# A change to a kernel

A Trainium2 kernel in raw Bass. Each change is traced through the code before it is run; then its result is given, and at the end why.

## The inputs

From the reference program:

~~~python
D_MODEL = 1024
BATCH = 1
SEQ = 256
DEPTH = 1
CHUNK = 64
ATT_HEADS = 8
HEAD_DIM = 64
ATT_WIDTH = ATT_HEADS * HEAD_DIM
LRU_WIDTH = D_MODEL - ATT_WIDTH
LRU_BLOCKS = 8
LRU_BLOCK_DIM = LRU_WIDTH // LRU_BLOCKS
CONV_WIDTH = 4
LRU_C = 8.0
Q_BLOCK = 128
N_GROUPS = 4
EXPERTS_PER_GROUP = 8
TOP_K_INNER = 2
D_EXPERT = 256
RMS_EPS = 1e-6
IN_SIZES = (ATT_WIDTH, ATT_WIDTH, ATT_WIDTH, ATT_HEADS, LRU_WIDTH, LRU_WIDTH)
IN_COLS = sum(IN_SIZES)
DEPTH_2 = 4
N_MIXERS = 3
D_FF = 2816
NORM_EPS = 1e-6
HALF_STEP = 0.5
ML_HEADS = 4
ML_DQK = D_MODEL // 8
ML_DV = D_MODEL // 4
ML_CHUNK = 64
ML_CONV = 4
ML_GATE_CAP = 15.0
ML_IN = 2 * ML_HEADS * ML_DQK + 2 * ML_HEADS * ML_DV + 2 * ML_HEADS
RW_HEAD = 64
RW_HEADS = D_MODEL // RW_HEAD
RW_LORA_W = 64
RW_LORA_A = 64
RW_LORA_G = 128
RW_LN_EPS = 64e-5
RT_HEADS = 4
RT_DK = D_MODEL // RT_HEADS
RT_DV = 2 * RT_DK
RT_CHUNK = 128
RT_ROPE_BASE = 10000.0
RT_IN = 2 * RT_HEADS * RT_DK + 2 * RT_HEADS * RT_DV
F32 = jnp.float32
def setup_inputs(seed=0):
    out = dict(first_inputs(seed))
    for name, value in second_inputs(seed + 1).items():
        if name != "x":
            out[name + "_2"] = value
    return out
def setup_inputs(seed=0):
    import zlib
    import numpy as np
    out = dict(_drawn_inputs(seed))
    spreads = {}
    factors = {'b_a': 8.0, 'b_x': 4.278, 'b_group': 2.821}
    for name, (base, spread) in spreads.items():
        noise = np.random.default_rng([zlib.crc32(name.encode()), seed]).standard_normal(out[name].shape)
        drawn = base * np.exp(spread * noise) if base else spread * noise
        out[name] = jnp.asarray(drawn.astype(out[name].dtype))
    for name, factor in factors.items():
        out[name] = (out[name] * factor).astype(out[name].dtype)
    return out
~~~

## The kernel

This version passes the check below. Parts that the changes do not touch are left out, as marked.

~~~python
from contextlib import ExitStack
import concourse.bass as bass
import numpy as np
from concourse import mybir
F32, F32R, I32 = mybir.dt.float32, mybir.dt.float32r, mybir.dt.int32
ACT, ALU = mybir.ActivationFunctionType, mybir.AluOpType
AX = mybir.AxisListType.X
P, T, D = 128, 256, 1024
KT, TT = D // P, T // P
RING, BANKS = 3, 4
PW = 256
EPS = 1e-6
# ... lines 13 to 16 left out
GROUPS, PER_GROUP = 4, 8
EXPERTS = GROUPS * PER_GROUP
# ... lines 19 to 22 left out
RW_HEADS, RW_N, RW_CHUNK = 16, 64, 64
# ... lines 24 to 31 left out
VEC_TILES = -(-VEC_ROWS // P)
# ... lines 33 to 90 left out
        self.hidden = 0
        self.end = "load"
# ... lines 93 to 99 left out
        if self.end in ("plain", "norm"):
# ... lines 101 to 106 left out
        self.end = "ready"
# ... lines 108 to 111 left out
    def ends(self, kind, times=1.0, home=0):
        self.end, self.times, self.late, self.home = kind, times, [self.p - 2, self.p - 1], home
# ... lines 114 to 121 left out
def block_kernel(nc, d, out, consts, decays):
    ctx = ExitStack()
    with ctx:
        def sem(name):
            return ctx.enter_context(nc.semaphore(name))
# ... lines 127 to 133 left out
        X = sb("X", [P, TT, D])
        act_at = top[0]
        act_both = sb("act_both", [P, KT, 2 * T], F32R)
        act_hi, act_lo = act_both[:, :, 0:T], act_both[:, :, T:2 * T]
        mix_hi = sb("mix_hi", [P, KT, T], F32R)
        mix_lo = sb("mix_lo", [P, KT, T], F32R)
        raw = sb("raw", [P, RING, KT * PW])
        w_hi = sb("w_hi", [P, RING, KT * PW], F32R)
        w_lo = sb("w_lo", [P, RING, KT * PW], F32R)
        gain_offset = [top[0]]
        gain = sb("gain", [P, D])
        vecs = sb("vecs", [P, VEC_TILES * P])
# ... lines 146 to 159 left out
        scratch = sb("scratch", [P, TT, D])
        silu_out = sb("silu_out", [P, 2, 2 * T])
        gated = sb("gated", [P, 2, 2 * T])
# ... lines 163 to 179 left out
        bank = [ctx.enter_context(nc.psum_tensor(f"bank{i}", [P, 512], F32)) for i in range(BANKS)]
        acc = [ctx.enter_context(nc.psum_tensor(f"acc{i}", [P, 512], F32)) for i in range(BANKS)]
        raw_loaded = [sem(f"raw_loaded{i}") for i in range(RING)]
        hi_made = sem("hi_made")
        lo_made = sem("lo_made")
        tensor_done = sem("tensor_done")
        evacuated = [sem(f"evacuated{i}") for i in range(BANKS)]
# ... lines 187 to 206 left out
        hi_done = sem("hi_done")
        hidden_ready = sem("hidden_ready")
        weighted = sem("weighted")
# ... lines 210 to 225 left out
        def C(name, rows=P):
            a, n = CON[name]
            return con[0:rows, a:a + n]
# ... lines 229 to 231 left out
        ident = C("ident")
# ... lines 233 to 239 left out
        def col_view(slot, cols=PW, rows=P):
            return raw[0:rows, slot, 0:KT * cols].rearrange("p (k c) -> p k c", c=cols)
        def row_view(slot, rows=P, tiles=2):
            return raw[0:rows, slot, 0:tiles * D].rearrange("p (k c) -> p k c", c=D)
        def act_split(act, slot, loads, used, size=KT * PW, rows=P):
# ... lines 245 to 248 left out
        def dve_split(dve, p, slot, size=KT * PW, rows=P):
# ... lines 250 to 263 left out
        def pe_result_free(pe, n):
            if n >= BANKS:
                pe.wait_ge(evacuated[n % BANKS], n // BANKS)
        def wait_evacuated(eng, n):
            eng.wait_ge(evacuated[n % BANKS], n // BANKS + 1)
        def split_product(pe, dst, l_hi, l_lo, r_hi, r_lo, start, stop):
            pe.matmul(dst, l_hi, r_hi, start=start, stop=False)
            pe.matmul(dst, l_hi, r_lo, start=False, stop=False)
            return pe.matmul(dst, l_lo, r_hi, start=False, stop=stop)
        def pe_columns_T(pe, b, slot, hi=act_hi, lo=act_lo, wait=None):
# ... lines 274 to 282 left out
            def product(k, low):
                w = slice(k * PW + m * P, k * PW + m * P + P)
                if low:
                    return pe.matmul(bank[b][:, 0:T], w_lo[:, slot, w], act_hi[:, k, :], start=False, stop=False)
                return pe.matmul(bank[b][:, :], w_hi[:, slot, w], act_both[:, k, :], start=k == 0, stop=k == KT - 1)
# ... lines 288 to 292 left out
        def pe_columns_tok(pe, b, slot, hi=act_hi, lo=act_lo):
# ... lines 294 to 299 left out
        def pe_narrow_half(pe, n, t, a, cols, wait=None):
# ... lines 301 to 313 left out
        def pe_rows(pe, slot, k0, start, hi=mix_hi, lo=mix_lo):
            for k in range(2):
                for t in range(TT):
                    for half in range(2):
                        w, tok = slice(k * D + half * 512, k * D + half * 512 + 512), slice(t * P, t * P + P)
                        last = split_product(pe, acc[2 * t + half][:, :], hi[:, k0 + k, tok], lo[:, k0 + k, tok],
                                             w_hi[:, slot, w], w_lo[:, slot, w], start and k == 0, False)
            return last
# ... lines 322 to 345 left out
        def pe_project(pe, c, panels, columns, first=0, **more):
# ... lines 347 to 358 left out
        def act_high(act, c, t, scale, dst=act_hi):
# ... lines 360 to 624 left out
            def turn():
                pe_turn(pe, c, 0, quarter=4 * c.x, n=n)
# ... lines 627 to 813 left out
            def product(un, h, i):
                dve.wait_ge(silu_ready, 2 * i + (c.silus + un))
                for m in range(2):
                    half_sum(un, h, 1, m, i)
                    cols = slice(m * T, m * T + T)
                    dve.tensor_tensor(gated[:, h, cols], silu_out[:, h, cols], gated[:, h, cols],
                                      ALU.mult).then_inc(product_made, 1)
# ... lines 821 to 868 left out
        for name, (first, rows) in VEC.items():
# ... lines 870 to 931 left out
        A_PANELS = [("v", 0), ("v", 1), ("rec", 0), ("rec", 1), ("gate", 0), ("gate", 1), ("q", 0), ("k", 0), ("q", 1), ("k", 1)]
        A_PAN = {key: j for j, key in enumerate(A_PANELS)}
        A_OUT = [2, 3, 0, 1]
        MOE_PANEL = len(A_PANELS) + len(A_OUT)
# ... lines 936 to 974 left out
        def pool_att(pool, c):
# ... lines 976 to 990 left out
            for m, w in ((a_bd, d["w_a"]), (x_bd, d["w_x"])):
                for h in range(2):
                    src = w[0].rearrange("(t h) i j -> h i t j", h=2)[h]
# ... lines 994 to 1003 left out
        def pe_att(pe, c):
# ... lines 1005 to 1010 left out
            def result(*key):
                pe_result_free(pe, N[key])
                return bank[N[key] % BANKS]
# ... lines 1014 to 1032 left out
            def turn(h):
                b = result("turn", h)
                att_dve.wait(pe, ("probs", h))
                for j3, src in enumerate((T, 0, P)):
                    last = pe.transpose(b[:, j3 * P:j3 * P + P], probs[:, h % 4, src:src + P], ident)
                done(last)
            def values(pair):
# ... lines 1040 to 1100 left out
        def act_att(act, c):
# ... lines 1102 to 1108 left out
            def got(*key):
                act.wait_ge(tensor_done, E[key])
                return bank[N[key] % BANKS]
            def read(last, *key):
                last.then_inc(evacuated[N[key] % BANKS], 1)
# ... lines 1114 to 1128 left out
            def ahead(x, j):
                q = c.p + A_PAN[x, j] + RING
                act_split(act, q % RING, loads(q), E[x, j])
# ... lines 1132 to 1144 left out
                    act.wait_ge(tensor_done, E["turn", h - 4])
# ... lines 1146 to 1151 left out
                    act.wait_ge(tensor_done, E["values", (h - 4) // 2])
# ... lines 1153 to 1220 left out
        def dve_att(dve, c):
            own = own_dve
            def first_split(p):
                if p == 0:
                    dve.wait_ge(mix_turned, 1)
                    dve.tensor_copy(vecs[:, 0:MIX_ROWS], acc[3][:, 0:MIX_ROWS]).then_inc(mix_ready, 1)
# ... lines 1227 to 1230 left out
            def read(last, *key):
                last.then_inc(evacuated[N[key] % BANKS], 1)
            def ahead(x, j):
                q = c.p + A_PAN[x, j] + RING
                dve_split(dve, q, q % RING)
# ... lines 1236 to 1269 left out
                read(dve.tensor_tensor(mix_lo[:, pair, :], bank[N["values", pair] % BANKS][:, 0:T],
                                       mix_hi[:, pair, :].bitcast(F32), ALU.subtract), "values", pair)
            att_dve.done(dve.memset(rec_in[:, :, 0:3], 0.0), "padded")
            dve.wait_ge(f_high, 1)
            dve.tensor_tensor(f_lo[:, :, :], f_w[:, :, :], f_hi[:, :, :].bitcast(F32), ALU.subtract).then_inc(f_low, 1)
            dve.wait_ge(vec_turned, 1)
            dve.tensor_copy(vecs[:, MIX_ROWS:], acc[0][:, MIX_ROWS:VEC_TILES * P]).then_inc(vec_ready, 1)
# ... lines 1277 to 1301 left out
            dve.tensor_tensor(narrow_lo[:, :, :], narrow[:, :, :], narrow_hi[:, :, :].bitcast(F32),
                              ALU.subtract).then_inc(narrow_low, 1)
# ... lines 1304 to 1345 left out
            dve_split(dve, c.p + 13, (c.p + 13) % RING)
            low(3)
# ... lines 1348 to 1354 stand in the diff
            "moe", ("share", [P, PER_GROUP, T]), ("xhi", [P, 3, KT * P], F32R), ("xlo", [P, 3, KT * P], F32R),
            ("back", [P, 3, T], F32R), ("slot", [P, 3, TT, P]), ("take", [P, 3, TT, P]),
# ... lines 1357 to 1365 left out
        take_made, slot_made = sem("take_made"), sem("slot_made")
        gathered_hi = sem("gathered_hi")
# ... lines 1368 to 1396 stand in the diff
            c.ends("plain")
            c.late = [c.p - 2, c.p - 1]
        def moe_slab(p):
            at = (p - MOE_PANEL) % RAW_RING
            spare = {0: 1, RAW_RING - 1: 0}.get(at)
# ... lines 1402 to 1410 stand in the diff
            flat = {"G": d["w_gate"][0].rearrange("g e (k p) c -> (g e) p k c", p=P),
                    "U": d["w_up"][0].rearrange("g e (k p) c -> (g e) p k c", p=P),
                    "D": d["w_down"][0].rearrange("g e (k p) c -> (g e) p k c", p=P)}
            sp.wait_ge(lo_made, MOE_PANEL)
            sp.wait_ge(order_known, 1)
            first = [sp.value_load(g_id[0:1, r:r + 1], min_val=0, max_val=GROUPS - 1) * PER_GROUP for r in range(GROUPS)]
            for (kind, u), p in MOE_PAN.items():
# ... lines 1418 to 1429 stand in the diff
                pe_turn(pe, c, t)
# ... lines 1431 to 1437 left out
            c.norm()
# ... lines 1439 to 1451 stand in the diff
            pe.wait_ge(groups_known, 1)
            pe.matmul(b[:, 0:4], C("tri"), onehot[:, 0, :], start=True, stop=True)
            pe.matmul(b[:, 4:8], C("ones"), onehot[:, 0, :], start=True, stop=False)
            pe.matmul(b[:, 4:8], C("tri"), onehot[:, 1, :], start=False, stop=True)
# ... lines 1456 to 1462 stand in the diff
                for j, r in enumerate(ranks):
# ... lines 1464 to 1467 left out
            for j in range(4):
                b = result("share", j)
                for h in range(2):
                    e = 2 * j + h
                    for t in range(TT):
                        last = pe.matmul(b[:, h * T + t * P:h * T + t * P + P], combine[:, t, e:e + 1].to_broadcast([P, P]),
                                         ident, start=True, stop=True)
                last.then_inc(tensor_done, 1)
            b = result("weight")
            for r in range(3):
                for t in range(TT):
# ... lines 1479 to 1566 stand in the diff
            def split(p, used):
                m = p - MOE_PANEL
# ... lines 1569 to 1572 left out
                act.wait_ge(tensor_done, used)
# ... lines 1574 to 1591 stand in the diff
                               b[:, 0:(ranks[1] - ranks[0]) * T], ACT.Copy).then_inc(evacuated[N["back", i] % BANKS], 1)
            split(MOE_PANEL, c.e)
            for j in range(4):
                b = got("share", j)
                act.activation(share[:, 2 * j:2 * j + 2, :].rearrange("p a t -> p (a t)"), b[:, :],
# ... lines 1597 to 1650 stand in the diff
                    a = a.unsqueeze(len(a.shape))
                return a.to_broadcast([P, *shape])
# ... lines 1653 to 1657 left out
            def got(*key):
                dve.wait_ge(tensor_done, E[key])
                return bank[N[key] % BANKS] if key in N else None
            def read(last, *key):
                last.then_inc(evacuated[N[key] % BANKS], 1)
            def split(p):
# ... lines 1664 to 1667 left out
                dve.tensor_tensor(w_lo[:, p % RING, :], moe_slab(p), w_hi[:, p % RING, :].bitcast(F32),
                                  ALU.subtract).then_inc(lo_made, 1)
# ... lines 1670 to 1685 stand in the diff
                 "logits")
# ... lines 1687 to 1698 left out
            dve.tensor_tensor(e_all[:, :, :], inner[:, :, :], over(small[:, 2, :], TT, 8),
                              ALU.subtract).then_inc(router, 1)
# ... lines 1701 to 1718 left out
            own(dve.tensor_reduce(t_pos[:, :], t_cum[:, :, :], AX, ALU.add))
# ... lines 1720 to 1728 stand in the diff
            own(dve.tensor_reduce(small[:, 3, :], g_exp[:, :, :], AX, ALU.add))
# ... lines 1730 to 1740 left out
            for t in range(TT):
                last = dve.tensor_tensor(combine[:, t, :].rearrange("p (g e) -> p g e", g=GROUPS),
                                         over(t_rank[:, t, :], GROUPS, 8),
                                         w8[:, t, :].unsqueeze(1).to_broadcast([P, GROUPS, 8]), ALU.mult)
                if t == 0:
# ... lines 1746 to 1752 stand in the diff
            split(MOE_PANEL + 1)
            split(MOE_PANEL + 2)
# ... lines 1755 to 1821 stand in the diff
            c.crossed()
# ... lines 1823 to 1826 left out
        def pe_final(pe, c):
            p, n, quarter = c.p, c.n, c.quarter
            first, second = ((w_hi[:, q % RING, :], w_lo[:, q % RING, :]) for q in (p, p + 1))
# ... lines 1830 to 1832 left out
            pe.wait_ge(lo_made, p + 1)
            pe_half(pe, n % BANKS, first, 0, after_norm(pe, c, 0))
            pe_turn(pe, c, 1, quarter=quarter)
            pe_half(pe, n % BANKS, first, 1, after_norm(pe, c, 1)).then_inc(tensor_done, 1)
            pe_result_free(pe, n + 1)
            pe.wait_ge(lo_made, p + 2)
# ... lines 1839 to 1843 left out
        def pool_final(pool, c):
            pool_load_gain(pool, c, d["final_norm"])
            g0 = norm_col(0, 0)
            pool.tensor_tensor(first_gain[:, :], V("final", 0, KT), vecs[:, g0:g0 + KT], ALU.mult).then_inc(first_gain_made, 1)
# ... lines 1848 to 1859 left out
        def act_final(act, c):
# ... lines 1861 to 1864 left out
            def x_sum(first, t):
                act.wait_ge(x_quarter, first + 2 * t + 1)
# ... lines 1867 to 1877 left out
        def dve_final(dve, c):
# ... lines 1879 to 1886 left out
            def x_sum(first, t):
                dve.wait_ge(x_quarter, first + 2 * t + 2)
# ... lines 1889 to 1991 left out
        def pe_ml(pe, c, r):
            pe_cross_halves(pe, c, ML_HOME)
            N, E = ml_places(c)
            def result(*key):
                pe_result_free(pe, N[key])
                return bank[N[key] % BANKS]
# ... lines 1998 to 2077 left out
        def act_ml(act, c, r):
            act_cross(act, c, norm_col(3 * r, 2), home=ML_HOME)
            N, E = ml_places(c)
            def got(*key):
                act.wait_ge(tensor_done, E[key])
                return bank[N[key] % BANKS] if key in N else acc[key[1]]
            def read(last, *key):
                last.then_inc(evacuated[N[key] % BANKS], 1)
            def ahead(x, j):
                q = c.p + ML_PAN[x, j] + RING
                act_split(act, q % RING, loads(q), E[x, j])
# ... lines 2089 to 2162 left out
        def dve_ml(dve, c, r):
# ... lines 2164 to 2168 left out
            def got(*key):
                dve.wait_ge(tensor_done, E[key])
                return bank[N[key] % BANKS] if key in N else acc[key[1]]
            def read(last, *key):
                last.then_inc(evacuated[N[key] % BANKS], 1)
            def ahead(x, j):
                q = c.p + ML_PAN[x, j] + RING
                dve_split(dve, q, q % RING)
            def conv(j):
                wait_evacuated(dve, N["q", j])
                for tap in range(4):
                    for k in (2 * j, 2 * j + 1):
                        src, w = ml_in[:, k, tap:tap + T], V("ml_conv", (4 * r + tap) * 8 + k)
# ... lines 2182 to 2269 left out
        def pool_ml(pool, c, r):
# ... lines 2271 to 2274 left out
            flat = lambda a: a[:, :, :].rearrange("p t h -> p (t h)")
# ... lines 2276 to 2322 left out
            def result(*key):
                pe_result_free(pe, N[key])
                return bank[N[key] % BANKS]
# ... lines 2326 to 2457 left out
            def ahead(x, j):
                q = c.p + RT_PAN[x, j] + RING
                dve_split(dve, q, q % RING)
# ... lines 2461 to 2505 left out
                    dve.wait_ge(tensor_done, E["turn", h - 2, 1])
# ... lines 2507 to 2513 left out
                    dve.wait_ge(tensor_done, E["turn", h, i])
# ... lines 2515 to 2869 left out
            def got(*key):
                act.wait_ge(tensor_done, E[key])
                return bank[N[key] % BANKS]
            def read(last, *key):
                last.then_inc(evacuated[N[key] % BANKS], 1)
# ... lines 2875 to 2882 left out
            def ahead(p, used):
                if p == RW_PAN["l1"]:
                    act.wait_ge(rw_extra, 32)
                elif p == RW_PAN["l2"]:
                    act.wait_ge(rw_extra2, 32)
                q = p0 + p
                act_split(act, q % RING, loads(q), used)
# ... lines 2890 to 3031 left out
            def got(*key):
                dve.wait_ge(tensor_done, E[key])
                return bank[N[key] % BANKS]
            def read(last, *key):
                last.then_inc(evacuated[N[key] % BANKS], 1)
# ... lines 3037 to 3054 left out
            def ahead(p):
                dve_split(dve, p0 + p, (p0 + p) % RING)
# ... lines 3057 to 3162 left out
                dve.wait_ge(tensor_done, E["T", ch])
# ... lines 3164 to 3190 left out
                    read(dve.tensor_tensor(yt, yt, x[:, :], ALU.add), "X", ch, l)
# ... lines 3192 to 3223 left out
                read(dve.tensor_tensor(y, eight(b[:, k0 * L:k1 * L]), rw_g[:, k0:k1, tok], ALU.mult), "turn", *part)
# ... lines 3225 to 3398 left out
~~~

## The check

Each version is built for the chip and then run in the instruction-level simulator with its race detector on. The run must end, and the outputs must be finite and agree with the reference within bounds. A version can fail by a data race, a semaphore race, a deadlock, NaN or inf, wrong values, a read of memory that it has not written, or a refusal by the build. The simulator fills memory that was never written with NaN and refuses most reads of bytes that still belong to an earlier tile.

## Change 1, to the kernel above

~~~diff
--- before.py
+++ after.py
@@ -1348,7 +1348,6 @@
             att_moved(c)
         RAW_MORE = 2
         RAW_RING = RING + RAW_MORE
-        DENSE = PER_GROUP
         (share, moe_xhi, moe_xlo, moe_back, moe_slot, moe_take, moe_raw, logits, onehot, pick, picked, inner, e_all, w8,
          combine, g_exp, small, g_key, g_above, g_rank, g_place, g_prod, g_id, t_prod, t_rank, t_pos, t_cum, t_slot,
          weight) = layout(
@@ -1368,29 +1367,37 @@
         product_ready = sem("product_ready")
         out_hi, out_lo = sem("out_hi"), sem("out_lo")
         moe_loaded = [sem(f"moe_loaded{i}") for i in range(RAW_RING)]
+        EXEC = [(r, e) for e in range(PER_GROUP) for r in (0, 3)] + [(r, e) for r in (1, 2) for e in range(PER_GROUP)]
+        SPARSE = (3, 1, 2)
+        HALF = P // 2
         MOE_PAN = {}
-        for u in range(EXPERTS):
-            for key in [("G", u), ("U", u)] + [("D", u - 1)] * (u > 0):
+        for i in range(EXPERTS):
+            for key in [("G", i)] + [("D", i - 2)] * (i > 1) + [("U", i)]:
                 MOE_PAN[key] = MOE_PANEL + len(MOE_PAN)
-        MOE_PAN["D", EXPERTS - 1] = MOE_PANEL + len(MOE_PAN)
-        GATHERS = [(r, half) for r in (1, 2, 3) for half in range(2)]
+        for i in (EXPERTS - 2, EXPERTS - 1):
+            MOE_PAN["D", i] = MOE_PANEL + len(MOE_PAN)
+        GATHERS = [(r, half) for r in SPARSE for half in range(2)]
         MOE_ORDER = [("logits",), ("count",)] + [("gather", *g) for g in GATHERS[:2]]
         MOE_ORDER += [("back", 0), ("back", 1)] + [("share", j) for j in range(4)] + [("weight",)]
-        MOE_GATHER = {}
-        for u in range(EXPERTS + 1):
-            if u < EXPERTS:
-                MOE_ORDER += [("G", u)] + [("T", u - 1)] * (u > DENSE) + [("U", u)]
-            if 0 < u < EXPERTS:
-                MOE_ORDER += [("D0", u - 1)] * (u > DENSE)
-                MOE_ORDER += [("T", u)] * (u == EXPERTS - 1)
-                MOE_ORDER += [("D", u - 1)]
-            if 1 <= u <= 4:
-                MOE_GATHER[u] = GATHERS[1 + u]
-                MOE_ORDER += [("gather", *GATHERS[1 + u])]
-        MOE_ORDER += [("D0", EXPERTS - 1), ("D", EXPERTS - 1), ("end",)]
+        MOE_SETUP = len(MOE_ORDER)
+        MOE_GATHER = {3 + 2 * j: g for j, g in enumerate(GATHERS[2:])}
+        MOE_USE, uses = {}, 0
+        for i, (r, e) in enumerate(EXEC):
+            MOE_ORDER += [("G", i)] + [("T", i - 1)] * (i > 0 and EXEC[i - 1][0] > 0)
+            MOE_ORDER += ([("D0", i - 2)] * (EXEC[i - 2][0] > 0) + [("D", i - 2)]) * (i > 1)
+            gathers = [("gather", *MOE_GATHER[i])] if i in MOE_GATHER else []
+            MOE_ORDER += [("U", i)] + gathers
+            for key in [("G", i), ("U", i)] + gathers:
+                uses += not (r and key == ("U", i))
+                MOE_USE[key] = uses - 1
+        MOE_ORDER += [("D0", EXPERTS - 2), ("T", EXPERTS - 1), ("D", EXPERTS - 2), ("D0", EXPERTS - 1), ("D", EXPERTS - 1), ("end",)]
         MOE_DONE = {k: j for j, k in enumerate(MOE_ORDER)}
-        MOE_RES = {k: j for j, k in enumerate(k for k in MOE_ORDER if k[0] not in ("D", "D0", "T", "end")
-                                              and not (k[0] in "GU" and k[1] >= DENSE))}
+        MOE_RES = {k: j for j, k in enumerate(MOE_ORDER[:MOE_SETUP])}
+        MOE_NTH = {i: sum(1 for x in EXEC[:i + 1] if x[0]) for i in range(EXPERTS)}
+        LAST_OF = {r: max(i for i, x in enumerate(EXEC) if x[0] == r) for r in SPARSE}
+        part_free = [sem(f"part_free{i}") for i in range(2)]
+        low_copied, rows_summed = sem("low_copied"), sem("rows_summed")
+        low_rows, row_sums = scratch[0:HALF, 0, 0:512], scratch[0:HALF, 0, 512:1024]
         def moe_moved(c):
             c.p += 3 * EXPERTS; c.n += len(MOE_RES); c.e += len(MOE_ORDER)
             c.hi += EXPERTS; c.hidden += EXPERTS
@@ -1402,9 +1409,9 @@
             if spare is not None:
                 return moe_raw[:, spare, :]
             return raw[:, (MOE_PANEL + 3 * EXPERTS + at - 1) % RING, :]
-        def moe_out_banks(N):
-            last = [bank[N[k, DENSE - j] % BANKS] for j in (2, 1) for k in "GU"]
-            return last[0:2], last[2:4]
+        def moe_banks(c):
+            n = c.n + len(MOE_RES)
+            return [bank[(n + j) % BANKS] for j in range(2)], [bank[(n + j) % BANKS] for j in (2, 3)]
         def moe_places(c):
             return ({k: c.n + j for k, j in MOE_RES.items()}, {k: c.e + j + 1 for k, j in MOE_DONE.items()})
         def sp_moe(sp, c):
@@ -1418,12 +1425,13 @@
                 at = (p - MOE_PANEL) % RAW_RING
                 if p >= MOE_PANEL + RAW_RING:
                     sp.wait_ge(lo_made, p - (RAW_RING - 1))
-                src = flat[kind][bass.ds(first[u // PER_GROUP] + u % PER_GROUP, 1)].rearrange("a p k c -> p (a k) c")
+                r, e = EXEC[u]
+                src = flat[kind][bass.ds(first[r] + e, 1)].rearrange("a p k c -> p (a k) c")
                 dst = moe_slab(p).rearrange("p (k c) -> p k c", c=D if kind == "D" else PW)
                 sp.dma_start(dst, src).then_inc(moe_loaded[at], 16)
         def pe_moe(pe, c):
             N, E = moe_places(c)
-            part, outs = moe_out_banks(N)
+            parts, outs = moe_banks(c)
             hidden0 = c.hidden
             pe.wait_ge(narrow_low, 1)
             for t in range(TT):
@@ -1439,13 +1447,22 @@
             def result(*key):
                 pe_result_free(pe, N[key])
                 return bank[N[key] % BANKS]
-            def gather(r, half):
-                b = result("gather", r, half)
-                pe.wait_ge(take_made, r)
+            def part(*key):
+                return parts[MOE_USE[key] % 2]
+            def part_ready(*key):
+                use = MOE_USE[key]
+                if use < 2:
+                    pe_result_free(pe, c.n + use)
+                else:
+                    pe.wait_ge(part_free[use % 2], use // 2)
+                return part(*key)
+            def gather(r, half, b):
+                cols = HALF if r == 3 else P
+                pe.wait_ge(take_made, SPARSE.index(r) + 1)
                 for k in range(4):
                     for t in range(TT):
                         col = (4 * half + k) * P
-                        last = pe.matmul(b[:, k * P:k * P + P], X[:, t, col:col + P], moe_take[:, r - 1, t, :],
+                        last = pe.matmul(b[:, k * cols:k * cols + cols], X[:, t, col:col + P], moe_take[:, r - 1, t, 0:cols],
                                          start=t == 0, stop=t == 1)
                 last.then_inc(tensor_done, 1)
             b = result("count")
@@ -1456,7 +1473,7 @@
             pe.matmul(b[:, 8:12], C("ones"), onehot[:, 0, :], start=True, stop=False)
             pe.matmul(b[:, 8:12], C("ones"), onehot[:, 1, :], start=False, stop=True).then_inc(tensor_done, 1)
             for g in GATHERS[:2]:
-                gather(*g)
+                gather(*g, result("gather", *g))
             pe.wait_ge(slot_made, 1)
             for i, ranks in enumerate(((0, 1), (2,))):
                 b = result("back", i)
@@ -1479,88 +1496,106 @@
                     last = pe.matmul(b[:, 8 * r:8 * r + 8], moe_slot[:, r, t, :], combine[:, t, 8 * r + 8:8 * r + 16],
                                      start=t == 0, stop=t == 1)
             last.then_inc(tensor_done, 1)
-            def columns(kind, u):
-                p = MOE_PAN[kind, u]
+            c.n += len(MOE_RES)
+            def columns(kind, i):
+                p, r = MOE_PAN[kind, i], EXEC[i][0]
                 slot = p % RING
                 pe.wait_ge(lo_made, p + 1)
-                if u < DENSE:
-                    pe_columns_T(pe, N[kind, u] % BANKS, slot).then_inc(tensor_done, 1)
-                    return
-                r, dst = u // PER_GROUP - 1, part[u % 2][:, PW * (kind == "U"):PW * (kind == "U") + PW]
-                for k in range(KT):
-                    w, x = slice(k * PW, k * PW + PW), slice(k * P, k * P + P)
-                    last = split_product(pe, dst, moe_xhi[:, r, x], moe_xlo[:, r, x], w_hi[:, slot, w], w_lo[:, slot, w],
-                                         k == 0, k == KT - 1)
+                if r == 0 or kind == "G":
+                    part_ready(kind, i)
+                b = part(kind, i)
+                if r == 0:
+                    for m in range(2):
+                        for k in range(KT):
+                            w = slice(k * PW + m * P, k * PW + m * P + P)
+                            last = split_product(pe, b[:, m * T:m * T + T], w_hi[:, slot, w], w_lo[:, slot, w],
+                                                 act_hi[:, k, :], act_lo[:, k, :], k == 0, k == KT - 1)
+                else:
+                    dst = b[:, PW * (kind == "U"):PW * (kind == "U") + PW]
+                    for k in range(KT):
+                        w, x = slice(k * PW, k * PW + PW), slice(k * P, k * P + P)
+                        if r == 3:
+                            pe.matmul(dst, moe_xhi[:, 2, x], w_hi[:, slot, w], start=k == 0, stop=False)
+                            last = pe.matmul(dst, moe_xhi[:, 2, x], w_lo[:, slot, w], start=False, stop=k == KT - 1)
+                        else:
+                            last = split_product(pe, dst, moe_xhi[:, r - 1, x], moe_xlo[:, r - 1, x], w_hi[:, slot, w],
+                                                 w_lo[:, slot, w], k == 0, k == KT - 1)
                 last.then_inc(tensor_done, 1)
-            def turn(u):
-                pe.wait_ge(product_ready, u - DENSE + 1)
+            def turn(i):
+                rows = HALF if EXEC[i][0] == 3 else P
+                pe.wait_ge(product_ready, MOE_NTH[i])
                 for m in range(2):
-                    last = pe.transpose(part[u % 2][:, m * P:m * P + P], gated[:, u % 2, m * P:m * P + P], ident)
+                    last = pe.transpose(part("G", i)[:, m * rows:m * rows + rows], gated[0:rows, i % 2, m * P:m * P + P],
+                                        ident[0:rows, 0:rows])
                 last.then_inc(tensor_done, 1)
-            def half_rows(u, half):
-                p, e, r = MOE_PAN["D", u], u % PER_GROUP, u // PER_GROUP
-                slot = p % RING
+            def rows_ready(i):
+                pe.wait_ge(lo_made, MOE_PAN["D", i] + 1)
+                pe.wait_ge(hidden_ready, hidden0 + i + 1)
+            def half_rows(i, half):
+                r, e = EXEC[i]
+                slot = MOE_PAN["D", i] % RING
                 if half == 0:
-                    pe.wait_ge(lo_made, p + 1)
-                    pe.wait_ge(hidden_ready, hidden0 + u + 1)
-                    if e == 0 and r > 1:
-                        pe.wait_ge(out_lo, 2 * (r - 1))
+                    rows_ready(i)
+                    if e == 0:
+                        s = SPARSE.index(r)
+                        if s:
+                            pe.wait_ge(out_lo, 2 * s)
+                        else:
+                            pe_result_free(pe, c.n + 2)
+                            pe_result_free(pe, c.n + 3)
                 for k in range(2):
-                    w, x = slice(k * D + half * 512, k * D + half * 512 + 512), 2 * (u % 2) + k
-                    last = split_product(pe, outs[half][:, :], mix_hi[:, x, 0:P], mix_lo[:, x, 0:P], w_hi[:, slot, w],
-                                         w_lo[:, slot, w], e == 0 and k == 0, e == PER_GROUP - 1 and k == 1)
+                    w, x = slice(k * D + half * 512, k * D + half * 512 + 512), 2 * (i % 4) + k
+                    start, stop = e == 0 and k == 0, e == PER_GROUP - 1 and k == 1
+                    if r == 3:
+                        pe.matmul(outs[half][:, :], mix_hi[:, x, 0:P], w_hi[:, slot, w], start=start, stop=False)
+                        last = pe.matmul(outs[half][:, :], mix_hi[:, x, 0:P], w_lo[:, slot, w], start=False, stop=stop)
+                    else:
+                        last = split_product(pe, outs[half][:, :], mix_hi[:, x, 0:P], mix_lo[:, x, 0:P], w_hi[:, slot, w],
+                                             w_lo[:, slot, w], start, stop)
                 last.then_inc(tensor_done, 1)
-            def rows(u):
-                p = MOE_PAN["D", u]
-                pe.wait_ge(lo_made, p + 1)
-                pe.wait_ge(hidden_ready, hidden0 + u + 1)
-                pe_rows(pe, p % RING, 2 * (u % 2), u == 0).then_inc(tensor_done, 1)
-            def scatter(r):
+            def rows(i):
+                if EXEC[i][0]:
+                    half_rows(i, 0)
+                    half_rows(i, 1)
+                else:
+                    rows_ready(i)
+                    pe_rows(pe, MOE_PAN["D", i] % RING, 2 * (i % 4), i == 0).then_inc(tensor_done, 1)
+            def scatter(s):
+                r, last_one = SPARSE[s], s == 2
                 for t in range(TT):
                     for half in range(2):
                         if t == 0:
-                            pe.wait_ge(out_lo, 2 * (r - 1) + half + 1)
+                            pe.wait_ge(out_lo, 2 * s + half + 1)
                         to, cols = moe_back[:, r - 1, t * P:t * P + P], slice(half * 512, half * 512 + 512)
                         pe.matmul(acc[2 * t + half][:, :], to, moe_xhi[:, r - 1, cols], start=False, stop=False)
-                        last = pe.matmul(acc[2 * t + half][:, :], to, moe_xlo[:, r - 1, cols], start=False, stop=r == 3)
-                        if r == 3:
+                        last = pe.matmul(acc[2 * t + half][:, :], to, moe_xlo[:, r - 1, cols], start=False, stop=last_one)
+                        if last_one:
                             last.then_inc(tensor_done if t == half == 1 else acc_done, 1)
-            for u in range(EXPERTS):
-                if u < DENSE:
-                    pe_result_free(pe, N["G", u])
-                elif u == DENSE:
-                    wait_evacuated(pe, N["G", DENSE - 2])
-                elif u == DENSE + 1:
-                    wait_evacuated(pe, N["U", DENSE - 2])
-                columns("G", u)
-                if u > DENSE:
-                    turn(u - 1)
-                if u < DENSE:
-                    pe_result_free(pe, N["U", u])
-                columns("U", u)
-                if u > DENSE + 1 and u % PER_GROUP == 1:
-                    scatter(u // PER_GROUP - 1)
-                if 1 <= u <= DENSE:
-                    rows(u - 1)
-                elif u > DENSE:
-                    if u == DENSE + 1:
-                        for kind in "GU":
-                            wait_evacuated(pe, N[kind, DENSE - 1])
-                    half_rows(u - 1, 0)
-                    if u == EXPERTS - 1:
-                        turn(u)
-                    half_rows(u - 1, 1)
-                if u in MOE_GATHER:
-                    gather(*MOE_GATHER[u])
+            for i in range(EXPERTS):
+                columns("G", i)
+                if i and EXEC[i - 1][0]:
+                    turn(i - 1)
+                if i > 1:
+                    rows(i - 2)
+                columns("U", i)
+                for s, r in enumerate(SPARSE):
+                    if i == LAST_OF[r] + 3:
+                        scatter(s)
+                if i in MOE_GATHER:
+                    gather(*MOE_GATHER[i], part_ready("gather", *MOE_GATHER[i]))
+            half_rows(EXPERTS - 2, 0)
+            turn(EXPERTS - 1)
+            half_rows(EXPERTS - 2, 1)
             half_rows(EXPERTS - 1, 0)
             half_rows(EXPERTS - 1, 1)
-            scatter(3)
+            scatter(2)
+            c.n -= len(MOE_RES)
             moe_moved(c)
         def act_moe(act, c):
             g = VEC["ffn_norm"][0]
             act_cross(act, c, g)
             N, E = moe_places(c)
-            part, outs = moe_out_banks(N)
+            parts, outs = moe_banks(c)
             def got(*key):
                 act.wait_ge(tensor_done, E[key])
                 return bank[N[key] % BANKS] if key in N else None
@@ -1574,18 +1609,21 @@
                 act.activation(w_hi[:, p % RING, :], moe_slab(p), ACT.Copy).then_inc(hi_made, 1)
             def ahead(kind, u):
                 split(MOE_PAN[kind, u] + RING, E[kind, u])
-            def gather(r, half):
-                b = got("gather", r, half)
+            def part(*key):
+                return parts[MOE_USE[key] % 2]
+            def gather(r, half, b):
+                act.wait_ge(tensor_done, E["gather", r, half])
+                cols = HALF if r == 3 else P
                 for j in range(4):
                     k = 4 * half + j
-                    last = act.activation(moe_xhi[:, r - 1, k * P:k * P + P], b[:, j * P:j * P + P], ACT.Copy,
+                    last = act.activation(moe_xhi[:, r - 1, k * P:k * P + cols], b[:, j * cols:j * cols + cols], ACT.Copy,
                                           scale=vecs[:, g + k:g + k + 1])
                 last.then_inc(gathered_hi, 1)
             act.wait_ge(router, 1)
             own_act(act.activation(g_exp[:, :, :], g_exp[:, :, :], ACT.Exp))
             act.activation(e_all[:, :, :], e_all[:, :, :], ACT.Exp).then_inc(router, 1)
             for r, half in GATHERS[:2]:
-                gather(r, half)
+                gather(r, half, bank[N["gather", r, half] % BANKS])
             for i, ranks in enumerate(((0, 2), (2, 3))):
                 b = got("back", i)
                 act.activation(moe_back[:, ranks[0]:ranks[1], :].rearrange("p a t -> p (a t)"),
@@ -1597,54 +1635,55 @@
                                ACT.Copy).then_inc(evacuated[N["share", j] % BANKS], 1)
             split(MOE_PANEL + 1, c.e)
             split(MOE_PANEL + 2, c.e)
-            def hidden_hi(u):
-                h = u % 2
-                if u < DENSE:
-                    wait_evacuated(act, N["U", u])
-                    act.activation(mix_hi[:, 2 * h:2 * h + 2, :].rearrange("p a b -> p (a b)"), gated[:, h, :],
-                                   ACT.Copy).then_inc(hi_done, 1)
-                else:
-                    got("T", u)
-                    act.activation(mix_hi[:, 2 * h:2 * h + 2, 0:P], part[h][:, 0:2 * P].rearrange("p (a b) -> p a b", a=2),
-                                   ACT.Copy).then_inc(hi_done, 1)
-            def outputs(u):
-                r = u // PER_GROUP - 1
+            def hidden_hi(i):
+                r, h, x = EXEC[i][0], i % 2, slice(2 * (i % 4), 2 * (i % 4) + 2)
+                if r == 0:
+                    act.wait_ge(dense_made, EXEC[i][1] + 1)
+                    act.activation(mix_hi[:, x, :].rearrange("p a b -> p (a b)"), gated[:, h, :], ACT.Copy).then_inc(hi_done, 1)
+                    return
+                act.wait_ge(tensor_done, E["T", i])
+                rows = HALF if r == 3 else P
+                act.activation(mix_hi[:, x, 0:rows], part("G", i)[:, 0:2 * rows].rearrange("p (a b) -> p a b", a=2),
+                               ACT.Copy).then_inc(hi_done, 1)
+            def outputs(i):
+                r = EXEC[i][0]
                 for half, kind in enumerate(("D0", "D")):
-                    got(kind, u)
-                    act.activation(moe_xhi[:, r, half * 512:half * 512 + 512], outs[half][:, :],
+                    act.wait_ge(tensor_done, E[kind, i])
+                    act.activation(moe_xhi[:, r - 1, half * 512:half * 512 + 512], outs[half][:, :],
                                    ACT.Copy).then_inc(out_hi, 1)
-            for u in range(DENSE):
-                b = got("G", u)
-                act.activation(silu_out[:, u % 2, :], b[:, :], ACT.Silu).then_inc(evacuated[N["G", u] % BANKS], 1)
-                ahead("G", u)
-                ahead("U", u)
-                hidden_hi(u)
-                if u:
-                    ahead("D", u - 1)
-                if u in MOE_GATHER:
-                    gather(*MOE_GATHER[u])
-            for u in range(DENSE, EXPERTS):
-                if u > DENSE:
-                    hidden_hi(u - 1)
-                ahead("G", u)
-                got("U", u)
-                act.activation(silu_out[:, u % 2, 0:PW], part[u % 2][:, 0:PW], ACT.Silu).then_inc(silu_made, 1)
-                if u < EXPERTS - 1:
-                    ahead("U", u)
-                    if u > DENSE and u % PER_GROUP == 0:
-                        outputs(u - 1)
-                    ahead("D", u - 1)
+            for i, (r, e) in enumerate(EXEC):
+                if r == 0:
+                    act.wait_ge(tensor_done, E["G", i])
+                    act.activation(silu_out[:, i % 2, :], part("G", i)[:, :], ACT.Silu).then_inc(part_free[MOE_USE["G", i] % 2], 1)
+                if i:
+                    hidden_hi(i - 1)
+                ahead("G", i)
+                if i > 1:
+                    ahead("D", i - 2)
+                    if i - 2 in LAST_OF.values():
+                        outputs(i - 2)
+                if r:
+                    act.wait_ge(tensor_done, E["U", i])
+                    src = part("G", i)[:, 0:PW]
+                    if r == 3:
+                        act.activation(low_rows, part("G", i)[HALF:P, :], ACT.Copy).then_inc(low_copied, 1)
+                        act.wait_ge(rows_summed, e + 1)
+                        src = row_sums[:, 0:PW]
+                    rows = HALF if r == 3 else P
+                    act.activation(silu_out[0:rows, i % 2, 0:PW], src, ACT.Silu).then_inc(silu_made, 1)
+                ahead("U", i)
+                if i in MOE_GATHER:
+                    gather(*MOE_GATHER[i], part("gather", *MOE_GATHER[i]))
             hidden_hi(EXPERTS - 1)
-            ahead("U", EXPERTS - 1)
             outputs(EXPERTS - 1)
             moe_moved(c)
-        silu_made = sem("silu_made")
+        silu_made, dense_made = sem("silu_made"), sem("dense_made")
         def dve_moe(dve, c):
             own = own_dve
             g = VEC["ffn_norm"][0]
             dve_cross(dve, c, g)
             N, E = moe_places(c)
-            part, outs = moe_out_banks(N)
+            parts, outs = moe_banks(c)
             hi0 = c.hi
             def over(a, *shape):
                 for _ in range(len(shape) + 1 - len(a.shape)):
@@ -1670,16 +1709,19 @@
             def ahead(kind, u):
                 split(MOE_PAN[kind, u] + RING)
             gathered = [0]
-            def gather(r, half):
-                b = bank[N["gather", r, half] % BANKS]
+            def part(*key):
+                return parts[MOE_USE[key] % 2]
+            def gather(r, half, b):
                 gathered[0] += 1
                 dve.wait_ge(gathered_hi, gathered[0])
+                cols = HALF if r == 3 else P
                 for j in range(4):
                     k = 4 * half + j
-                    x = slice(k * P, k * P + P)
-                    last = dve.scalar_tensor_tensor(moe_xlo[:, r - 1, x], b[:, j * P:j * P + P], vecs[:, g + k:g + k + 1],
+                    x = slice(k * P, k * P + cols)
+                    to = moe_xhi[:, r - 1, k * P + HALF:k * P + P] if r == 3 else moe_xlo[:, r - 1, x]
+                    last = dve.scalar_tensor_tensor(to, b[:, j * cols:j * cols + cols], vecs[:, g + k:g + k + 1],
                                                     moe_xhi[:, r - 1, x].bitcast(F32), ALU.mult, ALU.subtract)
-                read(last, "gather", r, half)
+                return last
             b = got("logits")
             rows = bias[:, 0:36].unsqueeze(1).to_broadcast([P, TT, 36])
             read(dve.tensor_tensor(logits[:, :, :], b[:, 0:72].rearrange("p (t c) -> p t c", t=TT), rows, ALU.add),
@@ -1720,9 +1762,10 @@
             dve.tensor_tensor(t_slot[:, :, :], t_rank[:, :, :], over(t_pos[:, :], TT, GROUPS),
                               ALU.mult).then_inc(slots_known, 1)
             dve.wait_ge(slots_known, 1)
-            for r in range(3):
+            for r in SPARSE:
+                cols = HALF if r == 3 else P
                 for t in range(TT):
-                    last = dve.tensor_scalar(moe_take[:, r, t, :], C("slot"), t_slot[:, t, r + 1:r + 2],
+                    last = dve.tensor_scalar(moe_take[:, r - 1, t, 0:cols], C("slot")[:, 0:cols], t_slot[:, t, r:r + 1],
                                              rstd[:, 2 + t:3 + t], ALU.is_equal, ALU.mult)
                 last.then_inc(take_made, 1)
             dve.wait_ge(router, 2)
@@ -1746,7 +1789,7 @@
                     own(last)
             last.then_inc(router, 1)
             for r, half in GATHERS[:2]:
-                gather(r, half)
+                read(gather(r, half, bank[N["gather", r, half] % BANKS]), "gather", r, half)
             split(MOE_PANEL)
             b = got("weight")
             read(dve.tensor_copy(weight[:, :, :].rearrange("p r e -> p (r e)"), b[:, 0:24]), "weight")
@@ -1755,67 +1798,75 @@
             wait_evacuated(dve, N["weight",])
             for j in range(4):
                 wait_evacuated(dve, N["share", j])
-            def product(u):
-                h = u % 2
-                if u < DENSE:
-                    wait_evacuated(dve, N["G", u])
-                    b = got("U", u)
+            def product(i):
+                (r, e), h = EXEC[i], i % 2
+                if r == 0:
+                    use = MOE_USE["G", i]
+                    dve.wait_ge(part_free[use % 2], use // 2 + 1)
                     s = silu_out[:, h, :].rearrange("p (a b) -> p a b", b=T)
-                    dve.tensor_tensor(s, s, share[:, u, :].unsqueeze(1).to_broadcast([P, 2, T]),
+                    dve.tensor_tensor(s, s, share[:, e, :].unsqueeze(1).to_broadcast([P, 2, T]),
                                       ALU.mult).then_inc(weighted, 1)
-                    dve.wait_ge(weighted, u + 1)
-                    read(dve.tensor_tensor(gated[:, h, :], silu_out[:, h, :], b[:, :], ALU.mult), "U", u)
-                else:
-                    r, e = u // PER_GROUP - 1, u % PER_GROUP
-                    dve.wait_ge(silu_made, u - DENSE + 1)
-                    dve.scalar_tensor_tensor(gated[:, h, 0:PW], silu_out[:, h, 0:PW], weight[:, r, e:e + 1],
-                                             part[h][:, PW:2 * PW], ALU.mult, ALU.mult).then_inc(product_ready, 1)
-            def hidden_lo(u):
-                h = u % 2
-                dve.wait_ge(hi_done, hi0 + u + 1)
-                if u < DENSE:
-                    dve.tensor_tensor(mix_lo[:, 2 * h:2 * h + 2, :].rearrange("p a b -> p (a b)"), gated[:, h, :],
-                                      mix_hi[:, 2 * h:2 * h + 2, :].rearrange("p a b -> p (a b)").bitcast(F32),
+                    dve.wait_ge(weighted, e + 1)
+                    dve.wait_ge(tensor_done, E["U", i])
+                    dve.tensor_tensor(gated[:, h, :], silu_out[:, h, :], part("U", i)[:, :], ALU.mult).then_inc(dense_made, 1)
+                    dve.wait_ge(dense_made, e + 1)
+                    dve.nop().then_inc(part_free[MOE_USE["U", i] % 2], 1)
+                    return
+                up, rows = part("U", i)[:, PW:2 * PW], P
+                if r == 3:
+                    dve.wait_ge(low_copied, e + 1)
+                    dve.tensor_tensor(row_sums, part("G", i)[0:HALF, :], low_rows, ALU.add).then_inc(rows_summed, 1)
+                    dve.wait_ge(rows_summed, e + 1)
+                    up, rows = row_sums[:, PW:2 * PW], HALF
+                dve.wait_ge(silu_made, MOE_NTH[i])
+                dve.scalar_tensor_tensor(gated[0:rows, h, 0:PW], silu_out[0:rows, h, 0:PW], weight[0:rows, r - 1, e:e + 1],
+                                         up, ALU.mult, ALU.mult).then_inc(product_ready, 1)
+            def hidden_lo(i):
+                r, h, x = EXEC[i][0], i % 2, slice(2 * (i % 4), 2 * (i % 4) + 2)
+                dve.wait_ge(hi_done, hi0 + i + 1)
+                if r == 0:
+                    dve.tensor_tensor(mix_lo[:, x, :].rearrange("p a b -> p (a b)"), gated[:, h, :],
+                                      mix_hi[:, x, :].rearrange("p a b -> p (a b)").bitcast(F32),
                                       ALU.subtract).then_inc(hidden_ready, 1)
-                else:
-                    dve.tensor_tensor(mix_lo[:, 2 * h:2 * h + 2, 0:P], part[h][:, 0:2 * P].rearrange("p (a b) -> p a b", a=2),
-                                      mix_hi[:, 2 * h:2 * h + 2, 0:P].bitcast(F32), ALU.subtract).then_inc(hidden_ready, 1)
-            def outputs(u):
-                r = u // PER_GROUP - 1
+                    return
+                rows = HALF if r == 3 else P
+                to = mix_hi[:, x, HALF:P] if r == 3 else mix_lo[:, x, 0:P]
+                dve.tensor_tensor(to, part("G", i)[:, 0:2 * rows].rearrange("p (a b) -> p a b", a=2),
+                                  mix_hi[:, x, 0:rows].bitcast(F32), ALU.subtract).then_inc(hidden_ready, 1)
+                dve.wait_ge(hidden_ready, c.hidden + i + 1)
+                dve.nop().then_inc(part_free[MOE_USE["G", i] % 2], 1)
+            def outputs(i):
+                r = EXEC[i][0]
                 for half in range(2):
                     cols = slice(half * 512, half * 512 + 512)
-                    dve.wait_ge(out_hi, 2 * r + half + 1)
-                    dve.tensor_tensor(moe_xlo[:, r, cols], outs[half][:, :], moe_xhi[:, r, cols].bitcast(F32),
+                    dve.wait_ge(out_hi, 2 * SPARSE.index(r) + half + 1)
+                    dve.tensor_tensor(moe_xlo[:, r - 1, cols], outs[half][:, :], moe_xhi[:, r - 1, cols].bitcast(F32),
                                       ALU.subtract).then_inc(out_lo, 1)
-            for u in range(DENSE):
-                ahead("G", u)
-                product(u)
-                ahead("U", u)
-                hidden_lo(u)
-                if u:
-                    ahead("D", u - 1)
-                if u in MOE_GATHER:
-                    gather(*MOE_GATHER[u])
-            for u in range(DENSE, EXPERTS):
-                if u > DENSE:
-                    hidden_lo(u - 1)
-                ahead("G", u)
-                product(u)
-                if u < EXPERTS - 1:
-                    ahead("U", u)
-                    if u > DENSE and u % PER_GROUP == 0:
-                        outputs(u - 1)
-                    ahead("D", u - 1)
+            for i in range(EXPERTS):
+                if i:
+                    hidden_lo(i - 1)
+                ahead("G", i)
+                if i > 1:
+                    ahead("D", i - 2)
+                    if i - 2 in LAST_OF.values():
+                        outputs(i - 2)
+                product(i)
+                ahead("U", i)
+                if i in MOE_GATHER:
+                    gather(*MOE_GATHER[i], part("gather", *MOE_GATHER[i])).then_inc(part_free[MOE_USE["gather", *MOE_GATHER[i]] % 2], 1)
             hidden_lo(EXPERTS - 1)
-            ahead("U", EXPERTS - 1)
             outputs(EXPERTS - 1)
             moe_moved(c)
         def pool_moe(pool, c):
             pool_cross(pool, c)
             pool.wait_ge(slots_known, 1)
-            for r in range(3):
+            for r in range(2):
                 for t in range(TT):
-                    last = pool.tensor_scalar(moe_slot[:, r, t, :], C("slot"), t_slot[:, t, r + 1:r + 2], None, ALU.is_equal)
+                    pool.tensor_scalar(moe_slot[:, r, t, :], C("slot"), t_slot[:, t, r + 1:r + 2], None, ALU.is_equal)
+            for t in range(TT):
+                for j in range(2):
+                    last = pool.tensor_scalar(moe_slot[:, 2, t, j * HALF:j * HALF + HALF], C("slot")[:, 0:HALF],
+                                              t_slot[:, t, 3:4], None, ALU.is_equal)
             last.then_inc(slot_made, 1)
             moe_moved(c)
         def final_crossed(c):
~~~

### Trace

1. Hunks in order, no judgement.
 - 1348: `DENSE` removed.
 - 1368: `EXEC`, `SPARSE`, `HALF`; new panel order `MOE_PAN`, new `MOE_ORDER`, `MOE_USE`, shortened `MOE_RES`; semaphores `part_free[0..1]`, `low_copied`, `rows_summed`; views `low_rows`, `row_sums` in `scratch`.
 - 1402, 1418: `moe_banks` picks four PSUM banks from `c.n + len(MOE_RES)`; `sp_moe` indexes experts by `EXEC`.
 - 1439 to 1479: `part`, `part_ready`, gather with 64 columns for r=3, then the PE body: `columns`, `turn`, `half_rows`, `rows`, `scatter` and the loop.
 - 1574, 1597: ACT gather, `hidden_hi`, `outputs`, loop; new `dense_made`.
 - 1670 to 1755: DVE gather, take masks, `product`, `hidden_lo`, `outputs`, loop with two `nop` increments.
 - pool: `moe_slot[:, 2]` is written twice, 64 columns each.

2. Schedule values. `EXEC` gives i=0 (0,0), i=1 (3,0), i=2 (0,1), i=3 (3,1), i=4 (0,2), up to i=15 (3,7); i=16..23 are r=1, i=24..31 are r=2. `LAST_OF` is {3:15, 1:23, 2:31}. Scatters stand at i=18, i=26 and after the loop. `GATHERS` is (3,0),(3,1),(1,0),(1,1),(2,0),(2,1), so `MOE_GATHER` is {3:(1,0), 5:(1,1), 7:(2,0), 9:(2,1)}.

3. Does `tensor_done` numbering follow PE order? PE emits G(i), T(i-1) if sparse, rows(i-2) as D0 and D or D alone, U(i), gather. `MOE_ORDER` appends in the same order. The tail is D0 30, T31, D30, D0 31, D31, end, equal to the printed calls. The numbering agrees.

4. Panels: i=0 gives 0,1; i=1 gives 2,3; i=2 gives G=4, D0=5, U=6; i=31 gives G=91, D29=92, U=93; then 94 and 95. ACT and DVE call `ahead` in G, D(i-2), U order, so splits run 3, 4, 5 up to 96. The old code also ended on offset 96. No gap.

5. Result count: `MOE_RES` falls from 31 to 11, a difference of 20, a multiple of BANKS=4, so later bank phases keep their alignment. Parts are banks (n, n+1) mod 4 and outs (n+2, n+3) mod 4. First uses go through `pe_result_free(pe, c.n + use)` and `c.n + 2`, `c.n + 3`, with `c.n` advanced beforehand. The setup results are therefore evacuated first.

6. Values for r=3. The smallest of four groups has at most 64 of 256 tokens, so HALF suffices if rank 3 is the smallest; the rank code is left out. `moe_xhi[:, 2]` holds high parts in columns 0:64 of each block (ACT) and low parts in 64:128 (DVE). The product then has high rows at 0:64 and low rows at 64:128, summed through `low_rows`. `moe_slot` duplicated in both halves makes the scatter add both. The algebra holds.

7. Hand count of `MOE_USE`, by `uses += not (r and key == ("U", i))`:
 - i=0 (dense): G use 0, U use 1.
 - i=1 (r=3): G use 2, U also 2.
 - i=2 (dense): G use 3, U use 4.
 - i=3 (r=3): G use 5, U also 5, gather (1,0) use 6.
 - i=4 (dense): G use 7, U use 8.
 Banks are use % 2. G(3) sits in part 1, gather in part 0, and G(4) in part 1 again.

8. Who frees each use? Dense G: ACT, `.then_inc(part_free[MOE_USE["G", i] % 2], 1)` on the Silu. Dense U: DVE `nop` after `dense_made`. Sparse G/U: DVE `nop` at the end of `hidden_lo(i)`. Gather: its last DVE operation. Both nops follow a wait on the producer's own completion semaphore, so they do not signal early.

9. Trips 0 to 2 on PE. G(0) and U(0) use the setup waits. G(1), use 2, waits `part_free[0]` >= 1, met by ACT's Silu of G(0). G(2), use 3, waits `part_free[1]` >= 1, met by DVE `product(0)`. Then `turn(1)`, `rows(0)`, and U(2), use 4, waits `part_free[0]` >= 2. That needs `hidden_lo(1)`, which needs T(1), already issued. ACT on trip 2 finishes Silu(G2), then `hidden_hi(1)`. This trip proceeds.

10. Trip 3. G(3), use 5, waits `part_free[1]` >= 2: use 1 and use 3 (Silu of G(2)) supply it. `rows(1)` and U(3) follow. The gather, use 6, waits `part_free[0]` >= 3: uses 0, 2 and 4, the last from `product(2)`. This trip also proceeds.

11. Trip 4: can G(4) start? `columns("G", 4)` calls `part_ready`, whose `pe.wait_ge(part_free[use % 2], use // 2)` is `part_free[1]` >= 3. The needed increments are uses 1, 3 and 5. Use 5 belongs to sparse G(3), released by `hidden_lo(3)`. That function first runs `dve.wait_ge(hi_done, hi0 + i + 1)`, and ACT's `hidden_hi(3)` first runs `act.wait_ge(tensor_done, E["T", i])`. T(3) is signalled by `turn(3)`, which the PE loop issues after G(4):
 `columns("G", i)` then `if i and EXEC[i - 1][0]: turn(i - 1)`.
 PE is blocked before it reaches `turn(3)`.

12. Could another increment fill the count? ACT's next on `part_free[1]` is Silu of G(4), itself behind PE. DVE's gather increments `part_free[0]`. `product(3)` takes the r=3 branch, which increments only `rows_summed` and `product_ready`. `part_free[1]` therefore stays at 2. Without a gather, the next G has the opposite parity to the sparse G and the scheme runs; the single extra use flips the parity. The same pattern recurs at i=5, 7 and 9.

13. Remaining places. The two engines' increments to one `part_free` are chained through PE's wait for all earlier uses, so their counts are not ambiguous. `low_rows` is rewritten only after ACT waits `rows_summed`; `row_sums` only after DVE waits `silu_made`. ACT moving PSUM partitions 64:128 to SBUF 0:64 uses quadrant starts. Whether `scratch` has another live use in this phase is left out.

14. Weighing: the cycle PE G(4) → `part_free[1]` use 5 → DVE `hidden_lo(3)` → ACT `hidden_hi(3)` → T(3) → PE after G(4) exists on every schedule, in plain program order and independent of data. Nothing else found precedes it. The forecast is a deadlock on trip 4 of the expert loop.

Verdict before the run: it deadlocks (chance of passing: 3 in 100).

### Result

The version deadlocked.

~~~text
DeadlockException: Deadlock detected!
simulate(): machine quiescent with 43 timeline(s) still parked — deadlock:
  core 0 I-10162: parked on SemWait { wait: SyncWait { sync_type: semaphore, id: 176, ant_name: Some("part_free1"), wait_mode: sem_ge_imm, wait_value: Some(3), wait_reg: None }, receive_overhead_ns: 29 }
  core 0 I-101
~~~

## Trying a fix

Step 11 found this fault: the printed wait on `part_free1` for value 3 matches `part_ready("G", 4)`, use 5 being unreleased. The message is cut and names no engine. A gather must not separate a sparse G from the next G; moving all four to dense trips also cures 5, 7 and 9.

~~~diff
--- before.py
+++ after.py
@@ -1381,5 +1381,5 @@
         MOE_ORDER += [("back", 0), ("back", 1)] + [("share", j) for j in range(4)] + [("weight",)]
         MOE_SETUP = len(MOE_ORDER)
-        MOE_GATHER = {3 + 2 * j: g for j, g in enumerate(GATHERS[2:])}
+        MOE_GATHER = {2 + 2 * j: g for j, g in enumerate(GATHERS[2:])}
         MOE_USE, uses = {}, 0
         for i, (r, e) in enumerate(EXEC):
~~~

Gathers now stand at 2, 4, 6 and 8. Sparse G(3) becomes use 6 and G(4) use 7, which needs only uses 1, 3 and 5, the last freed by the trip 2 gather. U(4), use 8, needs G(3), but `turn(3)` precedes it. Orders, use numbers and all engine loops derive from `MOE_GATHER`. A hidden fault in later trips, or another live use of `scratch`, remains the main risk. Chance of passing: 80 in 100.

The patched version passed the check.

The run confirms that the expert loop ends and the values agree with gathers on trips 2, 4, 6 and 8; the patched version was not run on a chip. The patch cures the fault: the lines that wait are unchanged, their counts follow `MOE_USE`, and the gather's use falls between dense U(i) and sparse G(i+1). It gives up no part of the change. "A gather must not separate a sparse G from the next G" holds for these loops. Issuing `turn(i - 1)` before `columns("G", i)` would not be enough by itself: on dense trip 4 ACT first waits for `E["G", i]` and only then calls `hidden_hi(i - 1)`, so the release of use 5 would still stand behind G(4).

## Why change 1 failed

A wait must be payable without any instruction that the waiting engine issues after it. The code breaks this rule in two ways: PE issues `turn(i - 1)` only after `columns("G", i)`, and on a dense trip ACT calls `hidden_hi(i - 1)` only after its wait for G(i). Before the change, the gathers ran on dense trips 1 to 4 and took results freed through `evacuated`, which needed no `turn`; the sparse trips alternated `part[u % 2]` with no gather among them. The Trainium skill's page "Debugging Trainium Hangs" lists unsatisfiable semaphore waits as a cause of hangs, so a chip would hang too (not run).

The trace in hindsight. The forecast was right, by the real cause. Step 11 decided it, using the counts of step 7. It follows one path of the cycle, through T(3); the path through ACT's own wait for G(4) is not in it. The recurrence that step 12 names at trips 5, 7 and 9 follows from the same parity flip, but the failing run did not reach those trips. Step 6 rested on left-out rank code, and step 13 left the other uses of `scratch` open; the patched version's simulator pass raises no complaint at either, which settles nothing about a chip.

To carry over. When two PSUM banks are handed out by a running use count, number the uses around every extra user such as a gather, and check that each wait's last needed release does not depend on an instruction the waiting engine issues later.
